# A change to a kernel

A Trainium2 kernel in raw Bass. Each change is traced through the code before it is run; then its result is given, and at the end why.

## The inputs

From the reference program:

~~~python
D_MODEL = 1024
BATCH = 1
SEQ = 256
DEPTH = 1
MEM_LEN = 256
D_MIX = D_MODEL
SSD_DIM = D_MIX // 2
SSD_HEAD_DIM = 64
SSD_HEADS = SSD_DIM // SSD_HEAD_DIM
SSD_GROUPS = 2
SSD_STATE = 64
CONV_K = 4
CHUNK = 128
SB_DIM = D_MIX - SSD_DIM
SB_HEAD_DIM = 64
SB_HEADS = SB_DIM // SB_HEAD_DIM
Q_BLOCK = 128
XA_HEADS = 4
XA_HEAD_DIM = 128
XA_DIM = XA_HEADS * XA_HEAD_DIM
D_FF = 4 * D_MODEL
EPS = 1e-5
GN = SSD_GROUPS * SSD_STATE
CONV_DIM = SSD_DIM + 2 * GN
IN_DIM = SSD_DIM + CONV_DIM + SSD_HEADS + 3 * SB_DIM
DEPTH_2 = 2
N_MIXERS = 2
N_CONV_LAYERS = (DEPTH_2 + N_MIXERS - 1) // N_MIXERS
N_NSA_LAYERS = DEPTH_2 // N_MIXERS
CONV_WIDTH = 31
N_HEADS = 16
HEAD_DIM = 64
N_KV = 4
GROUP = N_HEADS // N_KV
ROT_DIM = HEAD_DIM // 4
ROPE_THETA = 500000.0
CMP_LEN = 32
CMP_STRIDE = 16
CMP_HIDDEN = 256
SEL_LEN = 64
SEL_TOPK = 16
WINDOW = 512
D_FF_2 = 2816
FFN_CONV_WIDTH = 3
EPS_2 = 1e-6
PROJ_SIZES = (N_HEADS * HEAD_DIM,) + (N_KV * HEAD_DIM,) * 6 + (3 * N_HEADS,)
def setup_inputs(seed=0):
    out = dict(first_inputs(seed))
    for name, value in second_inputs(seed + 1).items():
        if name != "x":
            out[name + "_2"] = value
    return out
def setup_inputs(seed=0):
    import zlib
    import numpy as np
    out = dict(_drawn_inputs(seed))
    spreads = {}
    factors = {'conv_b': 3.416,
     'ssd_norm_g': 4.237,
     'sb_norm_g': 4.076,
     'norm_xa_g': 8.0,
     'norm_mem_g': 8.0,
     'norm_ff_g': 3.09,
     'conv_b_pw1_2': 3.88,
     'conv_ln_b_2': 4.075,
     'nsa_q_norm_2': 8.0,
     'nsa_kc_norm_2': 8.0,
     'nsa_ks_norm_2': 8.0,
     'nsa_kw_norm_2': 8.0,
     'nsa_pe_k_2': 8.0,
     'ffn_b_dw_2': 4.377}
    for name, (base, spread) in spreads.items():
        noise = np.random.default_rng([zlib.crc32(name.encode()), seed]).standard_normal(out[name].shape)
        drawn = base * np.exp(spread * noise) if base else spread * noise
        out[name] = __import__('jax').numpy.asarray(drawn.astype(out[name].dtype))
    for name, factor in factors.items():
        out[name] = (out[name] * factor).astype(out[name].dtype)
    return out
~~~

## The kernel

This version passes the check below. Parts that the changes do not touch are left out, as marked.

~~~python
from contextlib import ExitStack
import numpy as np
import concourse.bass as bass
from concourse import mybir
P = 128
T = 256
TT = T // P
D = 1024
KD = D // P
CH = 1024
RAW = 6
SPL = 4
AHEAD = 3
# ... lines 14 to 24 left out
MASKED = -float(2 ** 100)
# ... lines 26 to 30 left out
LAYERS = [("xbc", 6), ("q", 4), ("k", 4), ("z", 4), ("v", 4), ("mem_k", 4), ("mem_v", 4), ("w_out", 8),
# ... lines 32 to 34 left out
START = {}
_n = 0
for _name, _count in LAYERS:
    START[_name] = _n
# ... lines 39 to 51 left out
CONSTS = [("ident", 128), ("neg_ones", 128), ("neg_upto", 128), ("tri", 128), ("strict", 128),
# ... lines 53 to 67 left out
NORMS = ["mix", "mem", "ssd", "sb", "xa", "ff", "final", "mix2_0", "ln", "ffn2_0", "mix2_1", "ffn2_1"]
NORM = {n: i for i, n in enumerate(NORMS)}
NORM_DIM = {"ssd": 512, "sb": 512}
SQ_COUNT = {"ssd": 4, "sb": 4}
# ... lines 72 to 83 left out
def program(nc, x_d, mem_d, stream_d, vec_d, const_d, small_d, out_d):
    stack = ExitStack()
    with stack:
        def sb(name, shape, dt=F32, where=stack):
            return where.enter_context(nc.sbuf_tensor(name, shape, dt))
        sems = {}
        def sem(name):
            if name not in sems:
                sems[name] = stack.enter_context(nc.semaphore(name))
            return sems[name]
        X = sb("X", [P, KD, T])
        G = sb("G", [P, KD, T])
        GY = sb("GY", [P, KD, T])
        SQ = sb("SQ", [P, KD, T])
        sb("shift", [P, 432])
        XH, XL = sb("XH", [P, KD, T], F32R), sb("XL", [P, KD, T], F32R)
        YH, YL = sb("YH", [P, KD, T], F32R), sb("YL", [P, KD, T], F32R)
        sb("shift_back", [P, 80])
        WR = sb("WR", [P, RAW, CH])
        WH, WL = sb("WH", [P, SPL, CH], F32R), sb("WL", [P, SPL, CH], F32R)
        VEC = sb("VEC", [P, N_VEC])
        CON = sb("CON", [P, N_CONST])
        SML = sb("SML", [P, N_SMALL])
        LNV = sb("LNV", [P, T])
        RS = sb("RS", [P, T])
        RS2 = sb("RS2", [P, T])
        SSUM = sb("SSUM", [P, T])
# ... lines 111 to 116 stand in the diff
            inner.close()
            return got
        A = group([("XP", [P, 6, T + 4], F32), ("CV", [P, 6, T], F32), ("XB", [P, 6, T], F32),
                   ("ZT", [P, 4, T], F32), ("QT", [P, 4, T], F32), ("KT", [P, 4, T], F32),
                   ("V", [P, TT, 512], F32), ("MEM", [P, KD, T], F32),
                   ("MK", [P, 4, T], F32), ("MV", [P, TT, 512], F32),
                   ("DTR", [P, TT, 8], F32), ("DT", [P, TT, 8], F32), ("DTE", [P, TT, 8], F32), ("AN", [P, TT, 8], F32),
                   ("EAL", [P, 8], F32), ("ABC", [P, TT, 8, P], F32), ("MM0", [P, 8, P], F32),
                   ("BT", [P, P], F32),
                   ("CBM", [P, 4, P], F32), ("ACL", [P, 3, 8], F32), ("DS", [P, 8], F32), ("DSX", [P, 12], F32)])
        XP, CV, XB, ZT, QT, KT, V, MEM = (A[n] for n in ("XP", "CV", "XB", "ZT", "QT", "KT", "V", "MEM"))
        MK, MV, DTR, DT, DTE, AN, EAL = (A[n] for n in ("MK", "MV", "DTR", "DT", "DTE", "AN", "EAL"))
        ABC, BT = (A[n] for n in ("ABC", "BT"))
# ... lines 130 to 138 left out
        SBE = MEM[:, 0:4, :].rearrange("p k t -> p (k t)").rearrange("p (a n) -> p a n", a=2)
        SBP = G[:, 2:8, :].rearrange("p k t -> p (k t)").rearrange("p (a n) -> p a n", a=4)
        SBW = CV[:, 0:6, :].rearrange("p k t -> p (k t)").rearrange("p (a n) -> p a n", a=4)
        OS = QT
        B = group([("SG", [P, 2, T], F32), ("AT", [P, 2, T], F32), ("UP", [P, UPS, T + CONV_W - 1], F32),
                   ("CX", [P, KD, T], F32), ("MU", [P, T], F32), ("CD", [P, 2, T], F32), ("STK", [P, UPS, 4, STACKED], F32),
                   ("DG", [P, KD, 4 * QUADS, 32], F32)])
        SG, AT, UPAD, CX, MU, CD, STK, DG = (B[n] for n in ("SG", "AT", "UP", "CX", "MU", "CD", "STK", "DG"))
        C = group([("GU", [P, 2, T], F32), ("UH", [P, 2, T], F32R), ("UL", [P, 2, T], F32R),
                   ("TA", [P, 2, T], F32), ("AP_", [P, 2, T + 2], F32), ("CA", [P, 2, T], F32),
                   ("SA", [P, 2, T], F32), ("VA", [P, 2, T], F32)])
        GU, UH, UL, TA, APD, CA, SA, VA = (C[n] for n in ("GU", "UH", "UL", "TA", "AP_", "CA", "SA", "VA"))
        E = group([("HS", [P, 6, 2, T], F32),
                   ("QN", [P, 8, T], F32), ("QP", [P, 8, T], F32), ("KN", [P, 2, T], F32), ("KR", [P, 4, T], F32),
                   ("KCV", [P, 4, T], F32), ("CBUF", [P, 2, 4, T], F32),
                   ("NV", [P, TT, 512], F32), ("GT", [P, TT, 48], F32), ("RSN", [P, TT], F32),
                   ("ZF", [P, 2, 16, 60], F32),
                   ("H1T", [P, 2, T], F32), ("H1", [P, 2, 60], F32), ("KB", [P, 2, P], F32),
# ... lines 157 to 163 stand in the diff
        raw_loaded = [sem(f"raw_loaded{i}") for i in range(RAW)]
        w_high, w_low, w_used = sem("w_high"), sem("w_low"), sem("w_used")
        acc_free = sem("acc_free")
        x_ready, xh_ready, xl_ready = sem("x_ready"), sem("xh_ready"), sem("xl_ready")
        gy_ready, yh_ready, yl_ready = sem("gy_ready"), sem("yh_ready"), sem("yl_ready")
        sq_ready, nps_ready, rstd_ready = sem("sq_ready"), sem("nps_ready"), sem("rstd_ready")
        dve_chain, act_chain, pool_chain = sem("dve_chain"), sem("act_chain"), sem("pool_chain")
        def vec(name, i=0):
            return VEC[:, VCOL[name] + i:VCOL[name] + i + 1]
        def gain(name, k):
            return vec(GAIN[name], 8 * int(name[-1]) + k if name[-2] == "_" else k)
        def x_count(name, k):
            return 8 * (PREP[name] - 1) + k + 1
        def con(name, a=0, b=None):
            w = dict(CONSTS)[name]
            return CON[:, CCOL[name] + a:CCOL[name] + (w if b is None else b)]
# ... lines 180 to 184 left out
        for name, count in [("xbc", 6), ("q", 4), ("k", 4), ("z", 4), ("v", 2), ("mem_k", 4), ("mem_v", 2),
# ... lines 186 to 194 left out
        class Chain:
            def __init__(self, eng, sem_):
                self.eng, self.sem, self.base, self.k, self.turn, self.per = eng, sem_, 0, 0, None, 0
            def add(self, ins):
# ... lines 199 to 204 left out
            def link(self, ins):
                self.eng.wait_ge(self.sem, self.add(ins))
# ... lines 207 to 215 left out
        class Splitter:
            def __init__(self, one):
                self.one, self.issued = one, 0
            def to(self, n):
                while self.issued < min(n, last_chunk):
                    self.one(0, 0, self.issued)
                    self.issued += 1
            def in_loop(self, turn, per_turn, cs):
                self.one(turn, per_turn, cs)
            def ran(self, chunks):
                self.issued += chunks
        def plus(turn, per, n):
            return n if isinstance(turn, int) else turn * per + n
# ... lines 229 to 234 stand in the diff
            yield 0, 1
            if chain is None:
                with eng.Fori(0, UP_TURNS) as t:
                    for u in range(UP_STEPS):
                        yield t, 2 + u
            else:
                for t in chain.loop(UP_TURNS, per):
                    for u in range(UP_STEPS):
                        yield t, 2 + u
            for j in range(2 + UP_STEPS * UP_TURNS, UP_TILES):
                yield 0, j
        def SEG_P(h):
            return XB[:, 2 * (h % 2):2 * (h % 2) + 2, :]
        def XO(h):
            return (mis[:, 1, 0:T], mis[:, 1, 0:T], acc[:, 0, 0:T], acc[:, 1, 0:T])[h]
        def XS(h):
            return acc[:, h % 2, :]
        def XPT(h):
            return CV[:, 2 * (h % 2):2 * (h % 2) + 2, :]
        HS, QN, QP, KN, KR, KCV, CBUF, NV, GT = (E[n] for n in ("HS", "QN", "QP", "KN", "KR", "KCV", "CBUF", "NV", "GT"))
# ... lines 255 to 261 stand in the diff
        HE = GY[:, 6:8, :]
        QR, RH, SH, LH, T1, T2 = (HS[:, i] for i in range(6))
        def PP(i):
            flat = (CBUF.rearrange("p a g t -> p (a g t)")[:, 0:768], CBUF.rearrange("p a g t -> p (a g t)")[:, 768:1536],
                    HS.rearrange("p a b t -> p (a b t)")[:, 1536:2304])[i % 3]
            return flat.rearrange("p (e n) -> p e n", e=2)
        PT = HS.rearrange("p a b t -> p (a b t)")[:, 0:1536].rearrange("p (s e n) -> p s e n", s=2, e=2)
        NORMED = 12
        STEPS = 16
        def normed_chunk(n):
            return START["nsa_ks"] + n if n < 6 else START["nsa_q2"] + n - 6
        def normed_tile(n):
            return TILE["nsa_ks"] + n if n < 6 else TILE["nsa_q2"] + n - 6
        def pe_nsa(pe, tile, token_part, three, rstd_columns, chunk_ready, acc_ready):
            def head_sums(n):
# ... lines 277 to 280 left out
                pe.matmul(mis[:, 0, 0:w], con("block_ones"), SH[:, n % 2, 0:w], start=True, stop=True,
                          skip_group_check=True).then_inc(sem("hn_ps"), 1)
            def rotate(n):
# ... lines 284 to 287 left out
                pe.matmul(mis[:, 1, 0:T], con("rope"), x, start=True, stop=True,
# ... lines 289 to 316 left out
            def turn_hidden():
                pe.wait_ge(sem("h1t_done"), 2)
                for i in range(4):
                    ins = pe.transpose(big[:, 0, P * i:P * i + 60], H1T[0:60, i // 2, P * (i % 2):P * (i % 2) + P],
                                       con("ident")[0:60, 0:60])
# ... lines 322 to 365 left out
            def scores(i):
# ... lines 367 to 370 left out
                for q, o, n in ((slice(P, T), 0, T), (slice(0, P), T, P)):
                    for e in range(2):
                        h = slice(64 * e, 64 * e + 64)
                        pe.matmul(big[:, 2 * br + e, o:o + n], QP[h, j, q], k[h, 0:n], start=o == 0, stop=True,
                                  skip_group_check=True)
                for e in range(2):
                    ins = pe.matmul(big[:, 2 * br + e, P:P + T].rearrange("p (c n) -> p c n", c=2), IDR[:, :], NCR[:, :, :],
                                    start=False, stop=True, skip_group_check=True)
                ins.then_inc(sem("at_s"), 1)
            def turn(i):
# ... lines 381 to 383 left out
                for e in range(2):
                    for b in range(3):
                        c = (b + 1) % 3
                        ins = pe.transpose(mis[:, e, c * P:c * P + P], PP(i)[:, e, b * P:b * P + P], con("ident"))
                ins.then_inc(sem("at_t"), 1)
            def outputs(i):
                j, br = i // 2, i % 2
                o = acc[:, j % 2, 0:T]
                if br == 0:
                    q = slice(32 * (j % 4), 32 * (j % 4) + 32)
# ... lines 394 to 406 left out
            def turn_compressed():
                pe.wait_ge(acc_free, TILE["nsa_out"])
                pe.wait_ge(sem("pc_done"), 1)
                for s_ in range(2):
                    for tt in range(TT):
                        ins = pe.transpose(acc[:, 1, s_ * T + tt * P:s_ * T + tt * P + P],
                                           PC.rearrange("p (t j) n -> p t (j n)", t=2)[:, tt, s_ * P:s_ * P + P],
                                           con("ident"))
# ... lines 415 to 424 left out
        def act_nsa(act, ch, sp, rstd):
# ... lines 426 to 429 left out
            def head_rstd(n):
# ... lines 431 to 435 left out
                act.activation(RH[:, n % 2, 0:w], LH[:, n % 2, 0:w], ACT.Exp, scale=-0.5).then_inc(sem("hrs_done"), 1)
# ... lines 437 to 448 left out
            def sigmoid(x):
                link(act.activation(x, x, ACT.Ln, bias=1.0))
                return act.activation(x, x, ACT.Exp, scale=-1.0)
# ... lines 452 to 454 left out
            for n in range(NORMED + 1):
# ... lines 456 to 464 left out
                if n == 3:
                    act.wait_ge(sem("rsn_done"), 1)
                    act.wait_ge(sem("gate_ps"), 1)
                    for tt in range(TT):
                        last = ch.add(act.activation(GT[:, tt], big[:, 3, 64 * tt:64 * tt + 48], ACT.Exp,
                                                     scale=RSN[:, tt:tt + 1]))
                    act.wait_ge(act_chain, last)
                    sigmoid(GT[:, :, :]).then_inc(sem("gates"), 1)
                if n == 5:
                    sp.to(START["nsa_q2"] + AHEAD)
                    for kv in range(2):
                        act.wait_ge(acc_free, TILE["ck_w1"] + kv + 1)
                        link(act.activation(HE[0:60, kv], H1T[0:60, kv], ACT.Exp, scale=-1.0))
# ... lines 478 to 483 left out
            act.activation(SC[:, :, 0:N_CMP], SC[:, :, 0:N_CMP], ACT.Exp).then_inc(sem("sc_exp"), 1)
            sp.to(START["nsa_out"] + AHEAD)
            for i in range(STEPS + 5):
                if i < STEPS:
# ... lines 488 to 490 left out
                    for e in range(2):
                        for tt, (a, b) in ((1, (0, T)), (0, (T, P + T))):
                            ins = act.activation(PP(i)[:, e, a:b], big[:, 2 * (i % 2) + e, a:b], ACT.Exp,
                                                 bias=RM3[:, i % 3, e, 2 - 2 * tt:3 - 2 * tt],
                                                 accum_out=RM[:, i % 3, 0, 2 * e + tt:2 * e + tt + 1])
                            if (e, tt) != (1, 0):
                                ch.add(ins)
                    ins.then_inc(sem("at_exp"), 1)
                if i == 3:
                    act.wait_ge(sem("pct_ps"), 1)
                    act.activation(PCT.rearrange("p s t -> p (s t)"), acc[:, 1, :], ACT.Copy).then_inc(sem("pct_done"), 1)
                if i >= 6 and i % 2 == 0:
                    j = (i - 6) // 2
                    act.wait_ge(sem("at_o"), 2 * j + 2)
                    act.activation(YH[:, j], acc[:, j % 2, 0:T], ACT.Copy).then_inc(yh_ready, 1)
# ... lines 506 to 512 stand in the diff
            for i in range(4):
                used(START["nsa_kc"] + i)
                scaled(KCV[:, i], TILE["nsa_kc"] + i, wait=False)
                sp.to(START["nsa_kc"] + i + 1 + AHEAD)
            def normed(n):
                dve.wait_ge(sem("hrs_done"), n + 1)
                x = KN[:, n % 2] if n < 4 else QN[:, n - 4]
                g = vec("ks_g") if n < 2 else vec("kw_g") if n < 4 else GQ8[:, 0:1]
                dve.scalar_tensor_tensor(x, QR[:, n % 2], g, RH[:, n % 2], ALU.mult, ALU.mult).then_inc(sem("hqn_done"), 1)
            def rotated(n):
                x = KN[:, n % 2] if n < 4 else QN[:, n - 4]
                if n >= 6:
                    dve.wait_ge(sem("hp_done"), n - 5)
                dve.wait_ge(sem("hqn_done"), n + 1)
                link(dve.tensor_tensor(T1[:, n % 2], x, con("cos"), ALU.mult))
                dve.wait_ge(sem("rope_ps"), n + 1)
                dve.tensor_tensor(T2[:, n % 2], mis[:, 1, 0:T], con("sin"), ALU.mult).then_inc(sem("hrot_read"), 1)
                if n < 4:
                    dve.wait_ge(sem("hrot_read"), n + 1)
                    dve.tensor_tensor(KR[:, n], T1[:, n % 2], T2[:, n % 2], ALU.add).then_inc(sem("kr_done"), 1)
            def positions(kv):
                dve.wait_ge(sem(f"cbuf_loaded{kv}"), 64)
                pe_ = "pe_k" if kv == 0 else "pe_v"
                for a in range(2):
                    x = CBUF[:, kv, :, 16 * a:16 * a + 240].rearrange("p g (n b two) -> p b g n two", b=8, two=2)[:, :, :, :, 0]
                    v = VEC[:, VCOL[pe_] + 8 * a:VCOL[pe_] + 8 * a + 8].unsqueeze(2).unsqueeze(2).broadcast_to([P, 8, 4, N_CMP])
                    last = ch.add(dve.tensor_tensor(ZF[:, kv, 8 * a:8 * a + 8, :].rearrange("p b (g n) -> p b g n", g=4),
                                                    x, v, ALU.add))
                dve.wait_ge(dve_chain, last)
                dve.sem_inc(sem("zf_done"), 1)
            def gate_inputs():
                dve.wait_ge(sem("rst_ps"), 2)
                link(dve.tensor_copy(RST[:, :], big[:, 2, 0:2]))
                dve.tensor_scalar(RSN[:, :], RST[:, :], -1.0, None, ALU.mult).then_inc(sem("rsn_done"), 1)
# ... lines 547 to 552 left out
            def hidden_turned():
# ... lines 554 to 556 left out
                ch.add(dve.tensor_copy(H1[:, :, :], h1[:, 0, :, 0:60]))
                for s_ in range(2):
                    for ht in range(2):
                        o = HREP[:, s_, ht, :].rearrange("p (i e n) -> p i e n", i=4, e=2)[:, :, :, 0:N_CMP]
                        x = h1[:, 1, ht, 30 * s_:30 * s_ + 30].rearrange("p (e n) -> p e n", e=2).unsqueeze(1).broadcast_to(
                            [P, 4, 2, N_CMP])
                        last = ch.add(dve.tensor_copy(o, x))
                dve.wait_ge(dve_chain, last)
                dve.sem_inc(sem("hrep_done"), 1)
            def compressed():
# ... lines 567 to 569 left out
                dve.tensor_tensor(VB[:, :, :], big[:, 1, 0:T].rearrange("p (s d) -> p s d", s=2),
                                  con("v_mask").unsqueeze(1).broadcast_to([P, 2, P]), ALU.mult).then_inc(sem("vb_done"), 1)
            positions(0)
            for n in range(NORMED + 2):
# ... lines 574 to 588 left out
                if 2 <= n <= 3:
                    kv = n - 2
                    dve.wait_ge(sem("zh_done"), kv + 1)
                    dve.tensor_tensor(ZL[:, kv], ZF[:, kv], ZH[:, kv].bitcast(F32),
                                      ALU.subtract).then_inc(sem("zl_done"), 1)
# ... lines 594 to 606 left out
            for s_ in range(2):
                for e in range(2):
                    h, g = slice(64 * e, 64 * e + 64), 2 * s_ + e
# ... lines 610 to 616 left out
            mask = lambda name: con(name).rearrange("p (t n) -> p t n", t=2)[:, :, 0:N_CMP].unsqueeze(2).broadcast_to(
                [P, 2, 16, N_CMP])
            link(dve.tensor_tensor(by_tile, big[:, 0:2, 0:T].rearrange("p t (h n) -> p t h n", h=16)[:, :, :, 0:N_CMP],
                                   mask("cmp_neg"), ALU.add))
            link(dve.tensor_reduce(CM[:, 0, :], s_all, AX, ALU.max))
            link(dve.tensor_tensor(s_all, s_all, CM[:, 0, :].unsqueeze(2).broadcast_to([P, 32, N_CMP]), ALU.subtract))
            dve.sem_inc(sem("sc_in"), 1)
            def compressed_softmax():
                dve.wait_ge(sem("sc_exp"), 1)
                link(dve.tensor_tensor(by_tile, by_tile, mask("cmp_01"), ALU.mult))
                link(dve.tensor_reduce(CM[:, 1, :], s_all, AX, ALU.add))
                link(dve.tensor_scalar(CM[:, 1, :], CM[:, 1, :], 1e-30, None, ALU.max))
                link(dve.reciprocal(CM[:, 2, :], CM[:, 1, :]))
                dve.wait_ge(sem("gates"), 1)
                gate = GT.rearrange("p t (h x) -> p (t h) x", x=3)[:, :, 0]
                link(dve.tensor_tensor(CM[:, 3, :], CM[:, 2, :], gate, ALU.mult))
                dve.tensor_tensor(PC[:, :, 0:N_CMP], s_all, CM[:, 3, :].unsqueeze(2).broadcast_to([P, 32, N_CMP]),
                                  ALU.mult).then_inc(sem("pc_done"), 1)
            for i in range(STEPS + 5):
                if 2 <= i <= STEPS + 1:
                    r = RM[:, (i - 2) % 3]
# ... lines 638 to 644 left out
                if i < STEPS:
                    dve.wait_ge(sem("at_s"), i + 1)
                    m = RM3[:, i % 3]
# ... lines 648 to 659 left out
                if i >= 6 and i % 2 == 0:
                    j = (i - 6) // 2
                    dve.wait_ge(yh_ready, Y_BASE["nsa"] + j + 1)
                    dve.tensor_tensor(YL[:, j], acc[:, j % 2, 0:T], YH[:, j].bitcast(F32), ALU.subtract).then_inc(yl_ready, 1)
        def pool_nsa(pool):
            for x in (KB[:, :, :], HREP[:, :, :, :], PC[:, :, :]):
                pool.memset(x, 0.0).then_inc(sem("nsa_zeros"), 1)
            for n in range(4, NORMED):
                pool.wait_ge(sem("hrot_read"), n + 1)
                pool.tensor_tensor(QP[:, n - 4], T1[:, n % 2], T2[:, n % 2], ALU.add).then_inc(sem("hp_done"), 1)
            for i in range(STEPS):
                j, br, g = i // 2, i % 2, RG[:, i % 3]
                inverse = RM[:, i % 3, 1, :].rearrange("p (e t) -> p e t", e=2)
# ... lines 673 to 676 left out
                for c, n, tt in ((0, 2, 1), (2, 1, 0)):
                    pool.tensor_tensor(g[:, :, c:c + n], inverse[:, :, tt:tt + 1].broadcast_to([P, 2, n]),
                                       gate[:, :, tt:tt + 1].broadcast_to([P, 2, n]), ALU.mult).then_inc(sem("at_rg"), 1)
                pool.wait_ge(sem("at_rg"), 2 * i + 2)
                x = PP(i).rearrange("p e (c n) -> p (e c) n", c=3)
                pool.tensor_tensor(x, x, RG[:, i % 3].rearrange("p e c -> p (e c)").unsqueeze(2).broadcast_to([P, 6, P]),
# ... lines 683 to 713 left out
        def _(pe):
# ... lines 715 to 742 left out
            def rstd_columns(out, name):
                pe.wait_ge(rstd_ready, NORM[name] + 1)
                for tt in range(TT):
                    ins = pe.matmul(out[:, tt:tt + 1], RS[:, tt * P:tt * P + P], con("ident", 0, 1), start=True, stop=True,
# ... lines 747 to 814 left out
            for c in range(TT):
                for j in range(4):
                    ins = pe.transpose(big[:, c, j * P:j * P + P], XB[:, j, c * P:c * P + P], con("ident"))
                ins.then_inc(sem("xs_ps"), 1)
            for c in range(TT):
                for g in range(2):
                    h = slice(64 * g, 64 * g + 64)
# ... lines 822 to 824 left out
            pe.transpose(big[:, 3, 256:384], XB[:, 4, 0:P], con("ident")).then_inc(sem("bt_ps"), 1)
# ... lines 826 to 828 left out
            for c in range(TT):
                pe.matmul(mis[:, 1, 32 + 8 * c:40 + 8 * c], con("tri"), AN[:, c, :], start=True, stop=True,
# ... lines 831 to 835 left out
            for c in range(TT):
                for h in range(8):
                    ins = pe.matmul(big[:, 2 * c + h // 4, (h % 4) * P:(h % 4 + 1) * P], ABC[:, c, h, :], con("tri"),
                                    start=True, stop=True, skip_group_check=True)
                ins.then_inc(sem("seg_ps"), 1)
            mem_key(2)
            pe.wait_ge(sem("xcd_done"), 1)
            for g in range(2):
                ins = pe.matmul(mis[64 * g:64 * g + 64, 0, 0:256], BT[:, 64 * g:64 * g + 64],
                                XCD[:, 256 * g:256 * g + 256], start=True, stop=True, skip_group_check=True)
            ins.then_inc(sem("st_ps"), 1)
            mem_key(3)
            def scores(p):
# ... lines 849 to 862 stand in the diff
                half = slice(64 * (h % 2), 64 * (h % 2) + 64)
                return pe.matmul(big[half, 2 + p // 2, (p % 2) * T + c * P:(p % 2) * T + c * P + P],
                                 XC[:, c, 64 * h:64 * h + 64], MM[c][:, h, :], start=c == 0 and h % 4 < 2, stop=c == 0,
                                 skip_group_check=True)
            def carried(h):
                p, gs = h // 2, slice(64 * (h // 4), 64 * (h // 4) + 64)
                half = slice(64 * (h % 2), 64 * (h % 2) + 64)
                return pe.matmul(big[half, 2 + p // 2, (p % 2) * T + P:(p % 2) * T + T],
                                 ST[gs, (h % 4) * 64:(h % 4) * 64 + 64], CE[gs, h % 4, :], start=False, stop=True,
                                 skip_group_check=True)
            pe.wait_ge(sem("mm_done"), 1)
            for h in range(8):
                within(0, h)
            def later(h):
                pe.wait_ge(sem("sb_sp"), h + 1)
                z, s = big[:, h % 4, :], SBP[:, h % 4, :]
                pe.matmul(z[:, 0:T], con("neg_upto"), s[:, 0:T], start=False, stop=True, skip_group_check=True)
                pe.matmul(z[:, P:T], con("neg_ones"), s[:, T:T + P], start=False, stop=True, skip_group_check=True)
                pe.matmul(z[:, T:T + P], con("neg_upto"), s[:, T:T + P], start=False, stop=True,
                          skip_group_check=True).then_inc(sem("sb_c"), 1)
            token_part(START["mem_v"], TILE["mem_v"], YH, YL, 0)
# ... lines 884 to 891 left out
            def outputs(p):
                pe.wait_ge(sem("sb_w"), 2 * p + 2)
                if p >= 1:
                    pe.wait_ge(sem("os_done"), p)
                for m in range(2):
                    for e in range(2):
                        h = 2 * p + e
                        ins = pe.matmul(mis[64 * e:64 * e + 64, 1, m * P:T], V[:, m, 64 * h:64 * h + 64],
                                        SBW[:, h % 4, m * T:m * P + T], start=m == 0, stop=m == 1, skip_group_check=True)
                ins.then_inc(sem("sb_o"), 1)
            def value_half(n):
                token_part(START["mem_v"], TILE["mem_v"], YH, YL, n // 2, halves=[n % 2])
# ... lines 904 to 940 left out
            sum_squares("sb")
# ... lines 942 to 947 left out
            def xa_scores(h):
# ... lines 949 to 951 left out
                for tt in range(TT):
                    ins = pe.matmul(XS(h)[:, tt * T:tt * T + T], QT[:, h, tt * P:tt * P + P], MK[:, h, :],
                                    start=True, stop=True, skip_group_check=True)
                ins.then_inc(sem("xa_s"), 1)
            def xa_turn(h):
# ... lines 957 to 959 left out
                for m in range(2):
                    for tt in range(TT):
                        ins = pe.transpose(mis[:, 0, m * T + tt * P:m * T + tt * P + P],
                                           SEG_P(h)[:, tt, m * P:m * P + P], con("ident"))
# ... lines 964 to 1089 left out
        def _(act):
# ... lines 1091 to 1108 left out
            def rstd(name, out):
# ... lines 1110 to 1112 left out
                act.activation(out[:, :], LNV[:, :], ACT.Exp, scale=-0.5).then_inc(rstd_ready, 1)
# ... lines 1114 to 1123 left out
            link(act.activation(EAL[:, :], VEC[:, VCOL["a_log"]:VCOL["a_log"] + 8], ACT.Exp))
# ... lines 1125 to 1143 left out
            link(act.activation(DTE[:, :, :], DTE[:, :, :], ACT.Exp))
            act.activation(DTE[:, :, :], DTE[:, :, :], ACT.Ln, bias=1.0).then_inc(sem("dte_done"), 1)
            sp.to(START["mem_k"] + 2 + AHEAD)
            act.wait_ge(sem("ds_in"), 1)
            act.activation(DS[:, :], DS[:, :], ACT.Exp).then_inc(sem("ds_done"), 1)
            act.wait_ge(sem("seg_ps"), 2)
            act.activation(EA[:, :, :], big[:, 2:4, :].rearrange("p a (h l) -> p (a h) l", h=4),
                           ACT.Exp).then_inc(sem("ea_done"), 1)
            def sb_soft(h):
                act.wait_ge(sem("sb_z"), h // 2 + 1)
                if h >= 2:
                    act.wait_ge(sem("sb_sp"), h - 1)
                e = SBE[:, h % 2, 0:384]
                link(act.activation(e, big[:, h % 4, 0:384], ACT.Abs))
# ... lines 1158 to 1166 stand in the diff
                if c == 1:
                    sb_soft(0)
                    sb_soft(1)
                sp.to(START["mem_k"] + 3 + c + AHEAD)
            sb_exp(0)
            sb_exp(1)
            sb_soft(2)
            sb_soft(3)
            for p in range(4):
                act.wait_ge(sem("ys_done"), p + 1)
                act.activation(SQ[:, p], YS(p), ACT.Square).then_inc(sq_ready, 1)
            sb_soft(4)
            sp.to(START["mem_v"] + 1 + AHEAD)
# ... lines 1180 to 1182 left out
            sp.to(START["mem_v"] + 2 + AHEAD)
# ... lines 1184 to 1188 left out
            sp.to(START["mem_v"] + 3 + AHEAD)
# ... lines 1190 to 1192 left out
            sp.to(START["mem_v"] + 4 + AHEAD)
# ... lines 1194 to 1198 left out
            rstd("sb", RS2)
# ... lines 1200 to 1206 left out
            def xa_exp(h):
                act.wait_ge(sem("xa_nm"), h + 1)
                for tt in range(TT):
                    ch.add(act.activation(SEG_P(h)[:, tt, :], XS(h)[:, tt * T:tt * T + T], ACT.Exp,
# ... lines 1211 to 1281 left out
            for k in range(KD):
                act.wait_ge(gy_ready, GY_BASE["pw2"] + k + 1)
                silu = ch.add(act.activation(GY[:, k], GY[:, k], ACT.Silu, bias=vec("ln_b", k), scale=vec("ln_g", k)))
# ... lines 1285 to 1328 left out
        def _(dve):
            ch = Chain(dve, dve_chain)
            link = ch.link
            def low(turn, per, cs):
                dve.wait_ge(w_high, plus(turn, per, cs + 1))
                dve.tensor_tensor(WL[:, cs % SPL], WR[:, cs % RAW], WH[:, cs % SPL].bitcast(F32),
                                  ALU.subtract).then_inc(w_low, 1)
            sp = Splitter(low)
            def x_low(name, k, done=None):
# ... lines 1338 to 1340 left out
                dve.scalar_tensor_tensor(XL[:, k], X[:, k], gain(name, k), XH[:, k].bitcast(F32), ALU.mult,
                                         ALU.subtract).then_inc(xl_ready, 1)
# ... lines 1343 to 1348 left out
            def add_square(name, k, before=[0]):
# ... lines 1350 to 1354 left out
                ins = dve.tensor_tensor(SSUM[:, :], SQ[:, 0] if k == 1 else SSUM[:, :], SQ[:, k], ALU.add)
                if k < KD - 1:
                    before[0] = ch.add(ins)
                else:
                    ins.then_inc(sem("ssum_ready"), 1)
            def residual(ts, k, name):
                dve.tensor_tensor(X[:, k], acc[:, ts % 2, 0:T], X[:, k], ALU.add).then_inc(x_ready, 1)
# ... lines 1362 to 1376 left out
            def conv_in(j):
                x = lambda i: XP[:, j, i:i + T]
                w = lambda i: vec("conv_w", 4 * j + i)
                link(dve.tensor_scalar(CV[:, j], x(0), w(0), vec("conv_b", j), ALU.mult, ALU.add))
                for i in range(1, 4):
                    ins = dve.scalar_tensor_tensor(CV[:, j], x(i), w(i), CV[:, j], ALU.mult, ALU.add)
# ... lines 1383 to 1390 left out
            for j in range(4):
                used(START["q"] + j)
                t = TILE["q"] + j
                dve.scalar_tensor_tensor(QT[:, j], acc[:, t % 2, 0:T], 0.125, RS[:, :], ALU.mult,
# ... lines 1395 to 1398 left out
            for j in range(4):
                sp.to(START["k"] + j + 1 + AHEAD)
                used(START["k"] + j)
                dve.tensor_tensor(KT[:, j], acc[:, (TILE["k"] + j) % 2, 0:T], RS[:, :], ALU.mult).then_inc(acc_free, 1)
# ... lines 1403 to 1418 left out
            for tt in range(TT):
                ins = dve.scalar_tensor_tensor(DTR[:, tt], mis[:, 1, tt * 8:tt * 8 + 8], RST[:, tt:tt + 1],
                                               VEC[:, VCOL["dt_bias"]:VCOL["dt_bias"] + 8], ALU.mult, ALU.add)
                link(ins)
            dve.scalar_tensor_tensor(DTE[:, :, :], DTR[:, :, :], -1.0, DTR[:, :, :], ALU.mult,
                                     ALU.min).then_inc(sem("dtr_done"), 1)
            sp.to(START["mem_k"] + AHEAD)
            dve.wait_ge(sem("dte_done"), 1)
            link(dve.scalar_tensor_tensor(DT[:, :, :], DTR[:, :, :], 0.0, DTE[:, :, :], ALU.max, ALU.add))
            link(dve.scalar_tensor_tensor(AN[:, :, :], DT[:, :, :], -1.0,
                                          EAL[:, :].unsqueeze(1).broadcast_to([P, TT, 8]), ALU.mult, ALU.mult))
            dve.sem_inc(sem("an_done"), 1)
            dve.tensor_copy(ABC.rearrange("p c h l -> p (c h) l"),
                            AN.rearrange("p c h -> p (c h)").unsqueeze(2).broadcast_to([P, 16, P])).then_inc(
                sem("abc_done"), 1)
            def mem_key(j, ahead=True):
                if ahead:
                    sp.to(START["mem_k"] + j + 1 + AHEAD)
# ... lines 1437 to 1442 stand in the diff
                                       big[:, c, :].rearrange("p (h d) -> p h d", h=8),
                                       DT[:, c, :].unsqueeze(2).broadcast_to([P, 8, 64]), ALU.mult))
            dve.wait_ge(sem("bt_ps"), 1)
            dve.tensor_copy(BT[:, :], big[:, 3, 256:384])
            dve.wait_ge(sem("cb_ps"), 1)
            dve.tensor_tensor(CBM.rearrange("p (c g) s -> p g c s", c=2),
                              big[:, 2:4, 0:T].rearrange("p g (c s) -> p g c s", c=2),
                              con("tri").unsqueeze(1).unsqueeze(1).broadcast_to([P, 2, 2, P]),
                              ALU.mult).then_inc(sem("xs_read"), 1)
            dve.wait_ge(sem("acl_ps"), 1)
            link(dve.tensor_copy(ACL[:, :, :], mis[:, 1, 32:56].rearrange("p (c h) -> p c h", c=3)))
            dve.tensor_tensor(DS[:, :], ACL[:, 2, :], ACL[:, 0, :], ALU.subtract).then_inc(sem("ds_in"), 1)
            mem_key(0)
            mem_key(1)
            dve.wait_ge(sem("ds_done"), 1)
            dve.tensor_tensor(XCD[:, :].rearrange("p (h d) -> p h d", h=8), XC[:, 0].rearrange("p (h d) -> p h d", h=8),
                              DS[:, :].unsqueeze(2).broadcast_to([P, 8, 64]), ALU.mult).then_inc(sem("xcd_done"), 1)
            for c in range(TT):
                dve.wait_ge(sem("seg_ps"), c + 1)
                if c == 1:
                    dve.wait_ge(sem("ea_done"), 1)
# ... lines 1464 to 1480 stand in the diff
                    softplus(0)
                dve.wait_ge(sem("seg_exp"), c + 1)
                dve.tensor_tensor(MM[c].rearrange("p (g e) l -> p g e l", g=2),
                                  SEG[c].rearrange("p (g e) l -> p g e l", g=2),
                                  CBM[:, 2 * c:2 * c + 2, :].unsqueeze(2).broadcast_to([P, 2, 4, P]),
                                  ALU.mult).then_inc(sem("mm_done"), 1)
            for g in range(2):
                gs = slice(64 * g, 64 * g + 64)
                link(dve.tensor_tensor(CE[gs, :, :], XB[gs, 5, P:T].unsqueeze(1).broadcast_to([64, 4, P]),
# ... lines 1490 to 1500 stand in the diff
            dve.wait_ge(sem("z_silu"), 1)
            for p in range(4):
# ... lines 1503 to 1559 stand in the diff
            def sb_low(k):
                dve.wait_ge(yh_ready, Y_BASE["mixer"] + k + 1)
                dve.tensor_tensor(YL[:, k], GY[:, k], YH[:, k].bitcast(F32), ALU.subtract).then_inc(yl_ready, 1)
            for k in range(4, KD):
                dve.scalar_tensor_tensor(GY[:, k], OS[:, k - 4], vec("sb_g", k - 4), RS2[:, :], ALU.mult,
                                         ALU.mult).then_inc(gy_ready, 1)
                if k >= 6:
                    sb_low(k - 2)
            sb_low(KD - 2)
            sb_low(KD - 1)
            for j in range(2):
                used(START["w_out"] + j)
                residual(TILE["w_out"] + j, j, "xa")
# ... lines 1573 to 1575 left out
            for j in range(2, KD):
                used(START["w_out"] + j)
                if j in (2, 3):
                    dve.tensor_tensor(X[:, j], big[:, j - 2, 0:T], X[:, j], ALU.add).then_inc(x_ready, 1)
# ... lines 1580 to 1583 left out
            def add_wide(c, layer, ready, count=1, norm=None):
# ... lines 1585 to 1587 left out
                for b in range(4):
# ... lines 1589 to 1593 left out
                    dve.tensor_tensor(x, big[:, b, :], x, ALU.add).then_inc(ready, count)
# ... lines 1595 to 1602 left out
            def xa_divided(h):
                dve.wait_ge(sem("xa_p"), h + 1)
                link(dve.reciprocal(XSTAT[:, 2, h % 2, :], XSTAT[:, 1, h % 2, :]))
                dve.tensor_tensor(SEG_P(h), SEG_P(h), XSTAT[:, 2, h % 2, :].unsqueeze(2).broadcast_to([P, TT, T]),
                                  ALU.mult).then_inc(sem("xa_pn"), 1)
            def xa_low(h):
                dve.wait_ge(yh_ready, Y_BASE["xa"] + h + 1)
                dve.tensor_tensor(YL[:, h], XO(h), YH[:, h].bitcast(F32), ALU.subtract).then_inc(yl_ready, 1)
            for i in range(XA_HEADS):
# ... lines 1612 to 1616 left out
                dve.scalar_tensor_tensor(QT[:, i], big[:, i, 0:T], float(P) ** -0.5, RS[:, :], ALU.mult,
# ... lines 1618 to 1680 left out
            def gated(j):
# ... lines 1682 to 1685 left out
                dve.scalar_tensor_tensor(UPAD[:, j % UPS, CONV_W - 1:CONV_W - 1 + T], AT[:, j % 2], vec("b_pw1", 2 * j + 1), SG[:, j % 2],
                                         ALU.add, ALU.mult).then_inc(sem("up_ready"), 1)
            def own_taps(j, first, stop):
                for n in range(first, stop):
                    i = 4 * QUADS + n
                    x, w, o = UPAD[:, j % UPS, i:i + T], vec("w_own", OWN * j + n), CD[:, j % 2]
                    if n == 0:
                        dve.wait_ge(sem("up_ready"), j + 1)
                        link(dve.tensor_scalar(o, x, w, vec("b_dw", j), ALU.mult, ALU.add))
                    else:
                        link(dve.scalar_tensor_tensor(o, x, w, o, ALU.mult, ALU.add))
            def conv_out(j):
                dve.wait_ge(sem("taps_ps"), j + 1)
                dve.tensor_tensor(CX[:, j], big[:, j % 4, 0:T], CD[:, j % 2], ALU.add).then_inc(sem("cx_whole"), 1)
# ... lines 1700 to 1715 left out
            for k in range(KD):
                dve.tensor_tensor(CX[:, k], CX[:, k], MU[:, :], ALU.subtract).then_inc(sem("cx_centred"), 1)
# ... lines 1718 to 1720 left out
            for j in range(KD):
                used(START["pw2"] + j)
                t = TILE["pw2"] + j
                dve.scalar_tensor_tensor(X[:, j], acc[:, t % 2, 0:T], vec("b_pw2", j), X[:, j], ALU.add,
                                         ALU.add).then_inc(x_ready, 1)
                after_residual(j, "ffn2_0")
                sp.to(START["pw2"] + j + 1 + AHEAD)
            def ffn(i):
                C0, T0 = START[f"ffn{i}"], TILE[f"ffn{i}"]
                base_u, base_s = FF_TILES + i * UP_TILES, i * UP_TILES
                def step(turn, js, ca):
# ... lines 1732 to 1742 left out
                    ch.link(dve.tensor_scalar(CA[:, s], APD[:, s, 0:T], w(0), w(3), ALU.mult, ALU.add))
                    ch.link(dve.scalar_tensor_tensor(CA[:, s], APD[:, s, 1:1 + T], w(1), CA[:, s], ALU.mult, ALU.add))
                    dve.scalar_tensor_tensor(CA[:, s], APD[:, s, 2:2 + T], w(2), CA[:, s], ALU.mult,
                                             ALU.add).then_inc(sem("fconv_done"), 1)
# ... lines 1747 to 1785 left out
        def _(pool):
            def diagonals(j):
                n = 2 * QUADS
                w = VEC[:, VCOL["w_dw"] + n * j:VCOL["w_dw"] + n * (j + 1)]
                pool.tensor_tensor(DG[:, j // 2, n * (j % 2):n * (j % 2) + n], con("ident4").unsqueeze(1).broadcast_to([P, n, 32]),
                                   w.unsqueeze(2).broadcast_to([P, n, 32]), ALU.mult).then_inc(sem("diagonals"), 1)
# ... lines 1792 to 1795 left out
            def y_low(stage, k):
                pool.wait_ge(yh_ready, Y_BASE[stage] + k + 1)
                pool.tensor_tensor(YL[:, k], GY[:, k], YH[:, k].bitcast(F32), ALU.subtract).then_inc(yl_ready, 1)
            def u_low_part(turn, per, us):
                pool.wait_ge(sem("u_high"), plus(turn, per, us + 1))
                pool.tensor_tensor(UL[:, us % 2], GU[:, us % 2], UH[:, us % 2].bitcast(F32),
                                   ALU.subtract).then_inc(sem("u_low"), 1)
# ... lines 1803 to 1834 left out
def _constants():
# ... lines 1836 to 1852 left out
    parts = {
        "ident": np.eye(P), "neg_ones": -np.ones((P, P)),
        "neg_upto": -(i[:, None] >= i[None, :]).astype(f), "tri": (i[:, None] <= i[None, :]),
        "strict": (i[:, None] < i[None, :]), "block_ones": (i[:, None] // 64 == i[None, :] // 64),
        "rope": rope, "neg_causal": np.where(i[None, :] <= i[:, None], 0.0, MASKED),
        "cmp_neg": np.where(ok, 0.0, MASKED).reshape(P, 32), "cmp_01": ok.reshape(P, 32),
# ... lines 1859 to 1862 left out
def kernel(**inputs):
# ... lines 1864 to 1908 left out
    columns = {
        "mix_g": _features(a["norm_mix_g"][0], 8), "conv_w": taps(a["conv_w"][0], 6), "conv_b": _features(a["conv_b"][0], 6),
        "d_skip": _features(np.repeat(a["d_skip"][0], 64), 4), "ssd_g": _features(a["ssd_norm_g"][0], 4),
        "sb_g": _features(a["sb_norm_g"][0], 4), "xa_g": _features(a["norm_xa_g"][0], 8),
        "mem_g": _features(a["norm_mem_g"][0], 8), "ff_g": _features(a["norm_ff_g"][0], 8),
        "final_g": _features(a["final_g"], 8), "mix2_g": _features(a["mix_norm_g_2"].reshape(-1), 16),
# ... lines 1915 to 1932 left out
    arrays = {"x_t": feature_major(a["x"]), "mem_t": feature_major(a["mem"]), "weights": stream, "vectors": vectors,
# ... lines 1934 to 1942 left out
~~~

## The check

Each version is built for the chip and then run in the instruction-level simulator with its race detector on. The run must end, and the outputs must be finite and agree with the reference within bounds. A version can fail by a data race, a semaphore race, a deadlock, NaN or inf, wrong values, a read of memory that it has not written, or a refusal by the build. The simulator fills memory that was never written with NaN and refuses most reads of bytes that still belong to an earlier tile.

## Change 1, to the kernel above

~~~diff
--- before.py
+++ after.py
@@ -111,6 +111,8 @@
         ONES = sb("ONES", [P, P])
         EPS = sb("EPS", [P, 2])
         RST = sb("RST", [P, TT])
+        IDR = sb("IDR", [P, P], F32R)
+        NSR = sb("NSR", [P, 2, P], F32R)
         def group(specs):
             inner = ExitStack()
             got = {n: sb(n, s, dt, inner) for n, s, dt in specs}
@@ -157,7 +159,7 @@
                    ("KC", [P, 60], F32), ("VB", [P, 2, P], F32), ("GQ8", [P, 2], F32),
                    ("CM", [P, 4, 32], F32),
                    ("RM", [P, 3, 2, 4], F32), ("RM3", [P, 3, 2, 3], F32), ("RG", [P, 3, 2, 3], F32),
-                   ("IDR", [P, P], F32R), ("NCR", [P, 2, P], F32R)])
+                   ("NCR", [P, 2, P], F32R)])
         acc = stack.enter_context(nc.psum_tensor("acc", [P, 2, 512], F32))
         big = stack.enter_context(nc.psum_tensor("big", [P, 4, 512], F32))
         mis = stack.enter_context(nc.psum_tensor("mis", [P, 2, 512], F32))
@@ -229,6 +231,8 @@
         XSTAT = DSX[:, :].rearrange("p (s a t) -> p s a t", s=3, a=2)
         def YS(p):
             return ZT[:, p]
+        def diagonal(x):
+            return x.rearrange("p (a n) -> p a n", n=P)[:, 0:3:2, :]
         UP_STEPS = 4
         UP_TURNS = (UP_TILES - 4) // UP_STEPS
         def turns_of_up(eng, chain=None, per=0):
@@ -255,7 +259,7 @@
         ZF, H1T, H1, KB, KC, VB, GQ8 = (E[n] for n in ("ZF", "H1T", "H1", "KB", "KC", "VB", "GQ8"))
         ZH, ZL = (y.rearrange("p k t -> p (k t)")[:, 0:1920].rearrange("p (s b n) -> p s b n", s=2, b=16)
                   for y in (YH, YL))
-        CM, RM, RM3, RG, RSN, IDR, NCR = (E[n] for n in ("CM", "RM", "RM3", "RG", "RSN", "IDR", "NCR"))
+        CM, RM, RM3, RG, RSN, NCR = (E[n] for n in ("CM", "RM", "RM3", "RG", "RSN", "NCR"))
         PCT = H1T
         SC, PC = (GY[:, i:i + 2, :].rearrange("p k (a n) -> p (k a) n", n=16) for i in (0, 2))
         HREP = GY[:, 4:6, :].rearrange("p s (h m) -> p s h m", h=2)
@@ -506,7 +510,6 @@
         def dve_nsa(dve, ch, sp, used, scaled, rstd_done):
             link = ch.link
             link(dve.tensor_scalar(GQ8[:, 0:1], vec("q_g"), 0.125, None, ALU.mult))
-            link(dve.tensor_copy(IDR[:, :], con("ident")))
             dve.tensor_copy(NCR[:, :, :], con("neg_causal").unsqueeze(1).broadcast_to([P, 2, P])).then_inc(
                 sem("consts_rounded"), 1)
             rstd_done("mix2_1")
@@ -849,14 +852,20 @@
                 if p == 1:
                     pe.wait_ge(sem("y_read"), 4)
                 if p >= 2:
-                    pe.wait_ge(sem("sb_arg"), 2 * p - 2)
+                    pe.wait_ge(sem("sb_w"), 2 * p - 2)
                 for k, q, o, n in ((slice(0, P), slice(0, T), 0, T), (slice(P, T), slice(P, T), T, P)):
                     for e in range(2):
                         r = slice(64 * e, 64 * e + 64)
-                        ins = pe.matmul(big[:, (2 * p + e) % 4, o:o + n], KT[r, p, k], QT[r, p, q], start=o == 0, stop=True,
+                        pe.matmul(big[:, (2 * p + e) % 4, o:o + n], KT[r, p, k], QT[r, p, q], start=o == 0, stop=True,
+                                  skip_group_check=True)
+                for other in range(2):
+                    for e in range(2):
+                        r = slice(64 * (e ^ other), 64 * (e ^ other) + 64)
+                        ins = pe.matmul(diagonal(big[:, (2 * p + e) % 4, 0:384]), IDR[r, :], NSR[r, :, :], start=False, stop=True,
                                         skip_group_check=True)
                 ins.then_inc(sem("sb_z"), 1)
             pe.wait_ge(sem("seg_done"), 16)
+            pe.wait_ge(sem("masks_rounded"), 2)
             scores(0)
             def within(c, h):
                 p = h // 2
@@ -1158,9 +1167,10 @@
                 link(act.activation(e, e, ACT.Exp, scale=-1.0))
                 act.activation(e, e, ACT.Ln, bias=1.0).then_inc(sem("sb_ln"), 1)
             def sb_exp(h):
-                act.wait_ge(sem("sb_arg"), h + 1)
-                w = SBW[:, h % 4, :]
-                act.activation(w, w, ACT.Exp).then_inc(sem("sb_we"), 1)
+                act.wait_ge(sem("sb_c"), h + 1)
+                if h >= 4:
+                    act.wait_ge(sem("sb_o"), (h - 4) // 2 + 1)
+                act.activation(SBW[:, h % 4, :], big[:, h % 4, 0:384], ACT.Exp).then_inc(sem("sb_w"), 1)
             for c in range(TT):
                 act.wait_ge(sem("seg_done"), 8 * c + 8)
                 act.activation(SEG[c], SEG[c], ACT.Exp).then_inc(sem("seg_exp"), 1)
@@ -1437,6 +1447,9 @@
                 used(START["mem_k"] + j)
                 dve.tensor_copy(MK[:, j], acc[:, (TILE["mem_k"] + j) % 2, 0:T]).then_inc(acc_free, 1)
             dve.wait_ge(sem("const_loaded"), 16)
+            dve.tensor_copy(IDR[:, :], con("ident")).then_inc(sem("masks_rounded"), 1)
+            dve.tensor_scalar(NSR[:, :, :], con("strict").unsqueeze(1).broadcast_to([P, 2, P]), 1.0, -MASKED, ALU.subtract,
+                              ALU.mult).then_inc(sem("masks_rounded"), 1)
             for c in range(TT):
                 dve.wait_ge(sem("xs_ps"), c + 1)
                 link(dve.tensor_tensor(XC[:, c].rearrange("p (h d) -> p h d", h=8),
@@ -1464,17 +1477,12 @@
                 for h in range(8):
                     dve.tensor_scalar(SEG[c][:, h, :], big[:, 2 * c + h // 4, (h % 4) * P:(h % 4 + 1) * P],
                                       ACL[:, c, h:h + 1], 0.0, ALU.subtract, ALU.min).then_inc(sem("seg_done"), 1)
-            def diagonal(x):
-                return x.rearrange("p (a n) -> p a n", n=P)[:, 0:3:2, :]
-            strict = con("strict").unsqueeze(1).broadcast_to([P, 2, P])
             def softplus(h):
                 dve.wait_ge(sem("sb_ln"), h + 1)
                 if h >= 4:
                     dve.wait_ge(sem("sb_c"), h - 3)
-                s = SBP[:, h % 4, :]
-                link(dve.scalar_tensor_tensor(s, big[:, h % 4, 0:384], 0.0, SBE[:, h % 2, 0:384],
-                                              ALU.max, ALU.add))
-                dve.tensor_tensor(diagonal(s), diagonal(s), strict, ALU.mult).then_inc(sem("sb_sp"), 1)
+                dve.scalar_tensor_tensor(SBP[:, h % 4, :], big[:, h % 4, 0:384], 0.0, SBE[:, h % 2, 0:384],
+                                         ALU.max, ALU.add).then_inc(sem("sb_sp"), 1)
             for c in range(TT):
                 mem_key(2 + c, ahead=c == 0)
                 if c == 1:
@@ -1490,11 +1498,6 @@
                                        EA[gs, 4 * g:4 * g + 4, :], ALU.mult))
             dve.wait_ge(sem("st_ps"), 1)
             dve.tensor_copy(ST[:, :], mis[:, 0, 0:256]).then_inc(sem("ce_done"), 1)
-            def arg(h):
-                dve.wait_ge(sem("sb_c"), h + 1)
-                if h >= 4:
-                    dve.wait_ge(sem("sb_o"), (h - 4) // 2 + 1)
-                dve.tensor_scalar(SBW[:, h % 4, :], big[:, h % 4, 0:384], 0.0, None, ALU.min).then_inc(sem("sb_arg"), 1)
             sp.to(START["mem_k"] + 4 + AHEAD)
             softplus(1)
             dve.wait_ge(sem("y_ps"), 1)
@@ -1503,57 +1506,34 @@
                 dve.scalar_tensor_tensor(XP[:, p, 0:T], XB[:, p], vec("d_skip", p),
                                          big[:, 2 + p // 2, (p % 2) * T:(p % 2) * T + T], ALU.mult,
                                          ALU.add).then_inc(sem("y_read"), 1)
-                if p == 1:
-                    arg(0)
-            arg(1)
             def gate_y(p):
                 dve.wait_ge(sem("y_read"), p + 1)
                 dve.tensor_tensor(YS(p), XP[:, p, 0:T], ZT[:, p], ALU.mult).then_inc(sem("ys_done"), 1)
             def out_tile(p):
                 dve.wait_ge(sem("sb_o"), p + 1)
                 dve.tensor_copy(OS[:, p], mis[:, 1, 0:T]).then_inc(sem("os_done"), 1)
-            def weights(h):
-                dve.wait_ge(sem("sb_we"), h + 1)
-                d = diagonal(SBW[:, h % 4, :])
-                dve.tensor_tensor(d, d, strict, ALU.mult).then_inc(sem("sb_w"), 1)
-            gate_y(0)
-            gate_y(1)
-            weights(0)
-            weights(1)
-            gate_y(2)
-            gate_y(3)
+            for p in range(4):
+                gate_y(p)
             softplus(2)
             softplus(3)
-            arg(2)
+            sp.to(START["mem_v"] + 1 + AHEAD)
             out_tile(0)
-            arg(3)
-            sp.to(START["mem_v"] + 1 + AHEAD)
             softplus(4)
-            weights(2)
-            weights(3)
             softplus(5)
             sp.to(START["mem_v"] + 2 + AHEAD)
-            arg(4)
             softplus(6)
-            arg(5)
             out_tile(1)
-            weights(4)
             rstd_done("ssd")
             for k in range(4):
                 if k == 2:
                     softplus(7)
                 dve.scalar_tensor_tensor(GY[:, k], YS(k), vec("ssd_g", k), RS2[:, :], ALU.mult,
                                          ALU.mult).then_inc(gy_ready, 1)
-            weights(5)
-            arg(6)
             used(START["mem_v"] + 3)
             for tt in range(TT):
                 dve.tensor_copy(MV[:, tt], acc[:, (TILE["mem_v"] + tt) % 2, :]).then_inc(acc_free, 1)
             sp.to(START["mem_v"] + 3 + AHEAD)
-            arg(7)
             out_tile(2)
-            weights(6)
-            weights(7)
             sp.to(START["w_out"] + 4)
             out_tile(3)
             rstd_done("sb")
~~~

### Trace

1. Hunks in order, no judgement.
- Hunk 1: `IDR` [P,P] and `NSR` [P,2,P], both F32R, become permanent SBUF tensors.
- Hunk 2: `IDR` leaves group E.
- Hunk 3: `diagonal` moves to program scope.
- Hunk 4: the E unpacking loses `IDR`.
- Hunk 5: the NSA copy into `IDR` goes.
- Hunk 6, PE `scores(p)`: its wait is now `sb_w`, four mask matmuls are added into `big`, and PE waits on `masks_rounded` 2.
- Hunk 7, ACT `sb_exp`: reads `big` bank h%4, writes `SBW`, increments `sb_w`.
- Hunk 8: DVE writes `IDR` and `NSR`.
- Hunk 9: `softplus` loses its masking multiply.
- Hunks 10 and 11: `arg` and `weights` go; the DVE order changes.

2. Space. Permanent growth is 512 + 1024 = 1536 bytes per partition, and E shrinks by 512. E was about 66384 bytes and becomes 65872; A is 66608. The group maximum therefore does not rise through E. The sizes of VEC, CON, SML and of group B depend on unseen constants, so the total cannot be formed. The growth is small; a refusal for space stays a modest possibility.

3. Are the new operands written before use, and legal? DVE writes both after `dve.wait_ge(sem("const_loaded"), 16)`, each with an increment of `masks_rounded`. PE has `pe.wait_ge(sem("masks_rounded"), 2)` before `scores(0)`. Both increments come from one engine, and only the value 2 is awaited. Both tensors are written as F32R outputs, as `NCR` is, and both operands of the mask matmul are F32R. NSA's use of `IDR` comes later on the same PE queue, so the same wait covers it.

4. Mask value. `(strict - 1.0) * -MASKED` is 0 where key < query and -2^100 elsewhere. That power of two survives rounding. `diagonal(big[:, b, 0:384])` takes blocks 0 and 2: columns 0..127 and 256..383. By the score loop these are key block 0 against queries 0..127 and key block 1 against queries 128..255, exactly the diagonal blocks. Output is [128,2,128], moving operand [64,2,128]: 256 columns within one bank.

5. Does half an identity suffice? `IDR[r,:]` with r = 0:64 adds NSR's rows 0..63 to output rows 0..63 and zero elsewhere. For e = 0, `other` 0 uses r = 0:64 and `other` 1 uses 64:128; for e = 1 the halves come in reverse. Each bank gets both halves once. No inf arises, since 0 times 2^100 is 0.

6. Accumulation bits. The PSUM page says a first matmul clears the whole bank's bits on the quadrants written. The o = 0 matmul has `start` true and covers columns 0..255; the o = 256 one finds clear bits, overwrites and sets them. The mask matmuls have `start=False` and touch only columns whose bits are set, so they add. M is 128, so all quadrants are covered.

7. Row tiles: can two of them meet in one bank? The PSUM page warns that different row tiles may not write one bank at once. Bank A is 2p, B is 2p+1. The tail is: (A, rows 0..63), (B, rows 64..127), then (A, rows 64..127), (B, rows 0..63). The third needs row group 64..127, which the second occupies, so it starts after the second has streamed; the first began earlier with the same length. The fourth follows the third in start order and finds B's earlier writer streamed. The TensorE page says matmuls start and end in program order. The inner loop over `e` alternates banks, so neighbours that overlap are in different banks.

8. Bank reuse. `scores(2)` writes banks 0 and 1 after `sb_w` ≥ 2, that is, after `sb_exp(0)` and `sb_exp(1)`, the last readers of those banks. `scores(3)` waits for 4, which covers heads 2 and 3. DVE's `softplus` read precedes `sb_sp`, then `later`, then `sb_c`, then `sb_exp`, so the bank has one engine at a time. `scores(1)` keeps its `y_read` 4.

9. Values through the chain. At a masked entry Abs gives 2^100, Exp with scale -1 gives 0, and Ln with bias 1 gives 0. `softplus` gives max(-2^100, 0) + 0 = 0, the old masked value. `later` adds finite terms; the final Exp gives 0, as the old multiply by `strict` did. At an unmasked entry the exponent is z minus a sum that includes its own softplus, since `neg_upto` includes the diagonal. It is at most 0 apart from rounding, so dropping the `min` costs a relative error near that rounding.

10. `SBW` slots. `sb_exp(4)` overwrites slot 0 after `sb_o` ≥ 1, from `outputs(0)`; h = 7 waits for `sb_o` 2, from heads 2 and 3. `outputs(p)` waits `sb_w` 2p+2, now incremented by ACT on the writing instruction. For h < 4 the first writer of the CV bytes is now ACT behind `sb_c`, where DVE formerly wrote after `y_ps`. Do other live tensors share CV? The aliases (lines 130 to 138) and the place of `later(0)` on PE (884 to 891) are left out. XP, which `y` writes, is separate; nothing printed reads CV then.

11. `SBP` and `SBE`. `softplus(4)` waits `sb_c` ≥ 1, so `later(0)` has read slot 0. `sb_soft(2)` waits `sb_sp` ≥ 1, now carried by the instruction that read SBE slot 0. The removed `link` had only guarded the second DVE operation.

12. Deadlock. ACT printed order is `sb_exp(0)`, `sb_exp(1)`, `sb_soft(2)`, `sb_soft(3)`, four squares, `sb_soft(4)`. `sb_exp(1)` needs `softplus(1)`, which DVE issues before the `y` loop. DVE then issues four `gate_y` and `softplus(2)`, `softplus(3)`, needing `sb_ln` 3 and 4, both ahead of the squares. `sb_soft(4)` needs `scores(2)`, hence `sb_w` 2, already issued.
- `sp.to(mem_v + 1 + AHEAD)` now precedes `out_tile(0)`. It needs ACT's split after `sb_soft(4)`, which needs `sb_sp` 3, issued before. PE waits for `os_done` 1 only in `outputs(1)`.
- `sb_soft(6)` needs `scores(3)`, hence `sb_exp(2)` and `sb_exp(3)` earlier on ACT; lines 1180 to 1188 are left out. The old DVE order took `weights(2)` and `weights(3)` before `softplus(5)`, which suits that placement without proving it.

13. Removed waits. `sb_arg` and `sb_we` had their increments in `arg` and the old `sb_exp`; the printed waits on both are gone. `strict` in DVE scope has no printed user left, and `diagonal` is visible to PE by its new scope.

14. Weighing. No certain fault was found. The riskiest new access is the mask matmuls from the opposite row group into a bank just written, closed by the order in `(e ^ other)` and TensorE's program order. Remaining doubts are the unseen CV aliases, the ACT position of `sb_exp(2)` and `sb_exp(3)`, and total space. The forecast is a pass.

Verdict before the run: it passes the check (chance of passing: 82 in 100).

### Result

The version failed with a data race.

~~~text
PsumBankConflict: PSUM bank conflict (core 0): PE WRITE(big) and the earlier PE WRITE(big) both use PSUM bank 2, partitions 0-31, and nothing orders them: the earlier instruction is PE instruction #683 and engine PE is only synchronized with PE instructions through #628. PSUM collision: two Tensor Engine matmuls from different row tiles (stationary operands at SBUF partitions 0 and 64, tiling mode 64x128) write the same PSUM bank quadrant (partitions 0-127 and 0-127) without ordering. The PE array runs different row tiles of one tiling mode concurrently; on trn2 this is NRT error 1004 (PSUM_COLLISION) at 4 or more fp32 columns per matmul and silently wrong sums at 1-2 columns.
Prior Instruction I-922 :  PE Matmult out=[dt.float32@big_set:[[2048, 128], [256, 2], [1, 128]]] in=[dt.float32r@NSR_set:[[256, 64], [1, 256]], dt.float32r@IDR_set:[[128, 64], [1, 128]]] start_tensor_calc=False stop_tensor_calc=True tile_size=(64, 128) tile_position=(0, 0) 
Current Instruction I-924 :  PE Matmult out=[dt.float32@big_set:[[2048, 128], [256, 2], [1, 128]]] in=[dt.float32r@NSR_set+16384:[[256, 64], [1, 256]], dt.float32r@IDR_set+8192:[[128, 64], [1, 128]]] start_tensor_calc=False stop_tensor_calc=True tile_size=(64, 128) tile_position=(64, 0) 
~~~

## Trying a fix

The message names two PE writes of `big`. I-922, the earlier, has `IDR_set` and `NSR_set` at offset 0, tile position (0, 0); I-924, the current one, has +8192 and +16384, position (64, 0). These are e = 0 with `other` 0 and 1 in `scores`, both writing `big[:, (2 * p + e) % 4, 0:384]`; the one between goes to the other bank. Step 7 weighed this pair, but queue order does not keep two row tiles of one mode apart. Bank B has the same fault in reverse. The change's added loop with `e ^ other` set it off. A repair must give the masks no second row tile: one matmul per bank with all 128 rows of `IDR` and `NSR`, as NSA's `scores` does with `NCR` after its own 64-row tiles. A wait between halves would only add a stall.

~~~diff
--- before.py
+++ after.py
@@ -859,9 +859,7 @@
                         pe.matmul(big[:, (2 * p + e) % 4, o:o + n], KT[r, p, k], QT[r, p, q], start=o == 0, stop=True,
                                   skip_group_check=True)
-                for other in range(2):
-                    for e in range(2):
-                        r = slice(64 * (e ^ other), 64 * (e ^ other) + 64)
-                        ins = pe.matmul(diagonal(big[:, (2 * p + e) % 4, 0:384]), IDR[r, :], NSR[r, :, :], start=False, stop=True,
-                                        skip_group_check=True)
+                for e in range(2):
+                    ins = pe.matmul(diagonal(big[:, (2 * p + e) % 4, 0:384]), IDR[:, :], NSR[:, :, :], start=False, stop=True,
+                                    skip_group_check=True)
                 ins.then_inc(sem("sb_z"), 1)
             pe.wait_ge(sem("seg_done"), 16)
~~~

One full identity adds all 128 mask rows, so each bank gets the same sums as from both halves. The two masks use one full row tile and different banks; the switch from 64-row scores has its passing precedent in NSA. The last matmul still carries `sb_z`. The build accepted the space. What the first fault may hide is an early `SBW` write into unseen `CV` aliases, or a deadlock through left-out ACT lines; both seem less likely than a pass. Chance of passing: 80 in 100.

The patched version passed the check.

The pass confirms that one 128-row mask matmul per bank removes the conflict, and no hidden fault appeared in the simulator; the patched version was not run on a chip. It cures the fault, adds no wait, keeps the mask on PE and `sb_w`, and leaves the DVE steps removed. The first try's "A wait between halves would only add a stall" is false: a wait for the first half's completion would also order the two writes, so the full-height mask is one repair and not the only one.

## Why change 1 failed

The deciding rule is on the Trainium skill's PSUM page: different row tiles may not access one bank at the same time, and software must synchronize them. Before the change each score bank took its 64-row matmuls from one row tile, and DVE applied `strict` afterwards, so the printed score writes of one bank met no second 64-row tile. That page measured error 1004 at 4 or more fp32 columns for such writes, and each mask half writes 256. Whether this pair overlaps on a chip was not run.

The trace in hindsight. Step 7 went wrong. It raised the right question, then closed it with "so it starts after the second has streamed" and "The TensorE page says matmuls start and end in program order". Ordered starts and ends do not keep the writes of two row tiles apart. The claim that a busy row group delays the third matmul was timing reasoning of its own, while the PSUM page leaves the ordering to software. The printed loop holds no wait, and `r` flips between 0 and 64 for one bank: enough to see the fault.

Step 14 repeated that closure as its reason to pass. Step 6 holds as to bits, but puts the score writes and mask writes in one bank without asking about row tiles: bank A gets scores from rows 0..63, then a mask half from 64..127. The full-height mask of the patched version removes that pair too.

The doubts about `CV` aliases, the place of `sb_exp(2)` and `sb_exp(3)`, and total space did not turn into faults when the patched version ran.

To carry over. When two matmuls of one tiling mode that use less than the full height write the same partitions of one PSUM bank, adding or not, compare the start partitions of the stationary operands. If they lie in different row tiles, look for a wait on the first one's completion or an explicit drain before the second, since PE queue order alone does not count.
